# A change to a kernel

A Trainium2 kernel in Tile for eight cores. Each change is traced through the code before it is run; then its result is given, and at the end why.

## The inputs

From the reference program:

~~~python
D_MODEL = 1024
BATCH = 1
SEQ = 256
DEPTH = 2
N_A_LAYERS = DEPTH // 2
N_B_LAYERS = DEPTH - N_A_LAYERS
HEAD_DIM = 64
SB_HEADS = D_MODEL // HEAD_DIM
NSA_HEADS = D_MODEL // HEAD_DIM
NSA_KV_GROUPS = 4
NSA_HPG = NSA_HEADS // NSA_KV_GROUPS
CMP_LEN = 32
CMP_STRIDE = 16
CMP_HIDDEN = 256
SEL_LEN = 64
SEL_TOPK = 16
WINDOW = 512
D_FF = 4 * D_MODEL
ROPE_THETA = 500000.0
ROT_DIM = HEAD_DIM // 4
Q_BLOCK = 128
NORM_EPS = 1e-5
NEG = -1e30
FORCED_SCORE = 1e6
kernel_name = "yoco_stickbreaking_nsa_hybrid"
_drawn_inputs = setup_float32
def setup_float32(seed: int = 0) -> dict:
    key = jax.random.key(0)
    ks = jax.random.split(key, 16)
    f32 = jnp.float32
    def w(k, shape, fan_in):
        return jax.random.normal(k, shape, f32) * fan_in ** -0.5
    x = jax.random.normal(ks[0], (BATCH, SEQ, D_MODEL), f32)
    norm_gain = 1.0 + 0.02 * jax.random.normal(ks[1], (DEPTH, 2, D_MODEL), f32)
    sb_w_qkv = w(ks[2], (N_A_LAYERS, D_MODEL, 3 * SB_HEADS * HEAD_DIM), D_MODEL)
    sb_w_o = w(ks[3], (N_A_LAYERS, SB_HEADS * HEAD_DIM, D_MODEL), SB_HEADS * HEAD_DIM)
    kv_norm = 1.0 + 0.02 * jax.random.normal(ks[4], (D_MODEL,), f32)
    nsa_w_kv = w(ks[5], (D_MODEL, 3 * 2 * NSA_KV_GROUPS * HEAD_DIM), D_MODEL)
    cmp_pos = 0.1 * jax.random.normal(ks[6], (2, CMP_LEN, HEAD_DIM), f32)
    cmp_w1 = w(ks[7], (2, CMP_LEN * HEAD_DIM, CMP_HIDDEN), CMP_LEN * HEAD_DIM)
    cmp_w2 = w(ks[8], (2, CMP_HIDDEN, HEAD_DIM), CMP_HIDDEN)
    nsa_w_q = w(ks[9], (N_B_LAYERS, D_MODEL, NSA_HEADS * HEAD_DIM + 3 * NSA_HEADS), D_MODEL)
    nsa_gate_b = 0.1 * jax.random.normal(ks[10], (N_B_LAYERS, 3 * NSA_HEADS), f32)
    nsa_w_o = w(ks[11], (N_B_LAYERS, NSA_HEADS * HEAD_DIM, D_MODEL), NSA_HEADS * HEAD_DIM)
    mlp_w1 = w(ks[12], (DEPTH, D_MODEL, D_FF), D_MODEL)
    mlp_w2 = w(ks[13], (DEPTH, D_FF, D_MODEL), D_FF)
    final_norm = 1.0 + 0.02 * jax.random.normal(ks[14], (D_MODEL,), f32)
    return {"x": x, "norm_gain": norm_gain, "sb_w_qkv": sb_w_qkv, "sb_w_o": sb_w_o,
            "kv_norm": kv_norm, "nsa_w_kv": nsa_w_kv, "cmp_pos": cmp_pos, "cmp_w1": cmp_w1,
            "cmp_w2": cmp_w2, "nsa_w_q": nsa_w_q, "nsa_gate_b": nsa_gate_b, "nsa_w_o": nsa_w_o,
            "mlp_w1": mlp_w1, "mlp_w2": mlp_w2, "final_norm": final_norm}
def setup_float32(seed=0):
    import zlib
    import numpy as np
    out = dict(_drawn_inputs(seed))
    spreads = {}
    factors = {'kv_norm': 8.0, 'cmp_pos': 3.185, 'nsa_gate_b': 6.347, 'final_norm': 2.868}
    for name, (base, spread) in spreads.items():
        noise = np.random.default_rng([zlib.crc32(name.encode()), seed]).standard_normal(out[name].shape)
        drawn = base * np.exp(spread * noise) if base else spread * noise
        out[name] = __import__('jax').numpy.asarray(drawn.astype(out[name].dtype))
    for name, factor in factors.items():
        out[name] = (out[name] * factor).astype(out[name].dtype)
    return out
def setup_inputs():
    return {k: jnp.asarray(v).astype(jnp.bfloat16) for k, v in setup_float32(0).items()}
~~~

## The kernel

This version passes the check below. Lines that stand in the diff are not repeated here, as marked.

~~~python
import numpy as np
import ml_dtypes
import concourse.bass as bass
from contextlib import ExitStack
from concourse import mybir
BF = mybir.dt.bfloat16
F32 = mybir.dt.float32
AF = mybir.ActivationFunctionType
ALU = mybir.AluOpType
AX = mybir.AxisListType
GROUPS = [list(range(8))]
EPS = 1e-5
NEG = -1e30
ALL = ("core_a", "core_b", "hbm")
def input_shard_spec():
    return {
        "sb_w_o": (None, None, ALL),
        "nsa_w_o": (None, None, ALL),
# ... lines 19 to 31 stand in the diff
        if d < 8:
            perm[p + 8, p] = 1.0
        elif d < 16:
            perm[p - 8, p] = 1.0
    other = (i + 64) % 128
    n = np.arange(15)
# ... lines 38 to 45 stand in the diff
    for e in range(8):
        spread[e, 16 * e:16 * e + 16] = 1.0
# ... lines 48 to 56 stand in the diff
            where[key] = (at, at + a.shape[1])
            at += a.shape[1]
            parts.append(a)
        tables[name] = (np.concatenate(parts, axis=1).astype(np.float32).astype(ml_dtypes.bfloat16), where)
    ang = t[None, :] * (500000.0 ** (-np.arange(8) * 2.0 / 16))[:, None]
    cos = np.ones((128, 256))
    sin = np.zeros((128, 256))
    for p in range(128):
        d = p % 64
        if d < 16:
            cos[p] = np.cos(ang[d % 8])
            sin[p] = np.sin(ang[d % 8]) * (1.0 if d < 8 else -1.0)
# ... lines 69 to 83 stand in the diff
    P = es.enter_context(tc.psum_pool(name="psum", bufs=1))
    def one(name):
        return P.tile([128, 512], F32, tag="one", name=name, bufs=3)
    def two(name):
        return P.tile([128, 2, 512], F32, tag="two", name=name, bufs=2)
    mm = nc.tensor.matmul
    act = nc.scalar.activation
    dve = nc.vector
    pool = nc.gpsimd
    def halves(name, shape, dtype=BF):
        return [S.tile(shape, dtype, name=f"{name}_{t}") for t in range(2)]
    o_all = [halves(f"o_all{l}", [128, 8, 128]) for l in range(2)]
    h_all = [halves(f"h_all{l}", [128, 8, 128]) for l in range(3)]
    s_all = [S.tile([128, 8, 2], F32, name=f"s_all{l}") for l in range(3)]
    y_all = [halves(f"y_all{l}", [128, 8, 128]) for l in range(2)]
    f_all = halves("f_all", [128, 8, 128])
    shared = [t[:] for pair in (*o_all, *h_all, *y_all, s_all, f_all) for t in pair]
    cc = es.enter_context(tc.collective(replica_groups=GROUPS, shared_outs=shared, sems=19))
    sems = iter(cc.sems)
    def gather(dst, src, pat="R p f -> S p R f", **sizes):
        sem = next(sems)
        inc = cc.remote_dma_broadcast_einops(dst, src, remote_sem=sem, repeat=pat, sizes=sizes or None)
        cc.wait_inc(sem, inc, acquire=[dst])
    def a2a(dst, src, pat="R P S F -> S P R F"):
        sem = next(sems)
        inc = cc.remote_dma_broadcast_einops(dst, src, remote_sem=sem, rearrange=pat)
        cc.wait_inc(sem, inc, acquire=[dst])
    gate = [None]
    def dma(dst, src, eng=None):
        i = (eng or nc.sync).dma_start(out=dst, in_=src)
        if gate[0] is not None and eng is None:
            tc.add_manual_dep(
                i.ins, gate[0].ins.name,
                mybir.DependencyInfo(mybir.DependencyClass.Sync, mybir.DependencyReason.DATA),
                reason="keep bulk loads behind the exchange")
            gate[0] = None
        return i
    x_nat = halves("x_nat", [128, 1024])
    xv = ins["x"][0].rearrange("(t p) d -> p t d", p=128)
# ... lines 123 to 129 stand in the diff
    rows2 = W.tile([40, 128], BF, name="rows2")
    rows3 = W.tile([8, 128], BF, name="rows3")
    w_qkv = [[W.tile([128, 4, 128], BF, name=f"w_qkv{j}{h}") for h in range(2)] for j in range(3)]
    qkv_v = ins["sb_w_qkv"][0].rearrange("(h k p) (j c) -> p h k j c", p=128, j=3, h=2)
    x_sl = S.tile([128, 2, 128], BF, name="x_sl")
    w_o = [W.tile([128, 8, 128], BF, name=f"w_o{l}") for l in range(2)]
# ... lines 136 to 148 stand in the diff
    dma(cbt["b"][0][:], cbt["b"][1][:, :], nc.scalar)
    pid = nc.sync.partition_id()
    pid_dve = nc.vector.partition_id()
    grp = pid // 2
    nc.scalar.preload_act_table_set("natural_log_exp_and_others")
# ... lines 154 to 160 stand in the diff
        dma(w_2[l][h][:], ins["mlp_w2"][l].rearrange("(k p) f -> p k f", p=128)[:, h, :])
    kvv = ins["nsa_w_kv"].rearrange("(k p) (j g d) -> p k j g d", p=128, j=6, g=4)
    def load_kv(slot):
        s, half = divmod(slot, 2)
        jc = (0, 1, 2, 4, 3, 5)[slot]
        dma(w_kv[s][:, :, half * 64:(half + 1) * 64], kvv[:, :, jc, bass.ds(grp, 1), :].squeeze(2))
    nqv = ins["nsa_w_q"][0].rearrange("(k p) c -> p k c", p=128)
    c1v = ins["cmp_w1"].rearrange("c (l d) e -> c d l e", d=64)
    def load_c1(h):
        for c in range(2):
            dma(w_c1[h][c * 64:(c + 1) * 64, :, :], c1v[c, :, 8 * h:8 * h + 8, :])
    for h in range(2):
        load_qkv(0, h)
        load_qkv(1, h)
    for h in range(2):
        load_qkv(2, h)
    dma(x_sl[:], xv[:, :, bass.ds(pid * 128, 128)])
    load_wo(0, ins["sb_w_o"][0])
    for h in range(4):
        load_w1(0, h)
    dma(rows2[0:8, :], ins["kv_norm"].rearrange("(k p) -> k p", p=128))
# ... lines 182 to 187 stand in the diff
    def warm(n):
        for _ in range(n):
            mm(fill_p[:], fill_w[:, 0:128], fill_w[:], start=True, stop=True)
    EYE = S.tile([128, 128], BF, name="eye")[:]
    eye32 = S.tile([128, 128], F32, name="eye32")
    for e in (EYE, eye32[:]):
# ... lines 194 to 199 stand in the diff
    pool.memset(ones[:], 1.0)
    neg_ones = S.tile([128, 128], BF, name="neg_ones")
    pool.memset(neg_ones[:], -1.0)
    va = S.tile([128, 2, 2, 65], BF, name="va")
    pool.memset(va[:], 1.0)
    vcm = S.tile([15, 65], BF, name="vcm")
    pool.memset(vcm[:], 1.0)
# ... lines 207 to 212 stand in the diff
    ss = S.tile([128, 2], F32, name="ss")
    junk = T.tile([128, 1024], BF, name="junk")
    warm(N_START)
    pg = one("pg")
    mm(pg[:, 0:32], rows[:], EYE[0:32, 0:32], start=True, stop=True)
# ... lines 218 to 230 stand in the diff
            if t == 1 and b == 1:
# ... lines 232 to 260 stand in the diff
    for h in range(2):
        mm(z0[:, h, 0:128], EYE, C["m_strict"], start=True, stop=False)
    for h in range(2):
# ... lines 264 to 274 stand in the diff
        for lst, nm_, dt in ((zc, "zc", F32), (ez, "ez", F32), (lz, "lz", F32), (sp, "sp", BF), (at, "at", BF)):
            lst.append(S.tile(shape, dt, name=f"{nm_}{i}"))
    for i in range(3):
        dve.tensor_scalar(zc[i][:], zs[i], 80.0, None, op0=ALU.min)
        act(ez[i][:], zc[i][:], AF.Exp)
        act(lz[i][:], ez[i][:], AF.Ln, bias=1.0)
    pv = one("pv")
    for t in range(2):
        for k in range(8):
            mm(pv[:, t * 128:(t + 1) * 128], xT[t][:, k, :], w_qkv[2][k // 4][:, k % 4, :], start=k == 0, stop=k == 7)
    v_sb = halves("v_sb", [128, 128])
    warm(N_ATT)
    po = [two(f"po{t}") for t in range(2)]
    o_sb = halves("o_sb0", [128, 128])
    def attend(t, h):
        r = slice(64 * h, 64 * h + 64)
        for s in range(t + 1):
            a = at[0][:, h, :] if t == 0 else at[1 + h][:, s * 128:(s + 1) * 128]
# ... lines 293 to 298 stand in the diff
        else:
            z, p = z1[i - 1], sp[i]
            for s in range(2):
# ... lines 302 to 321 stand in the diff
            act(w, w, AF.Copy, scale=g)
        else:
            dve.tensor_scalar(w, w, g, None, op0=ALU.mult)
    def fold_w1(l, at_col):
        for k in range(8):
            fold(act if k // 2 == 3 else dve, w_1[l][k // 2][:, k % 2, :], at_col + k)
    fold_w1(0, 8)
    def send_sums(l, hs):
        sqs = halves(f"sqs{l}", [128, 128])
        ps = two(f"ps{l}")
        for t in range(2):
            act(sqs[t][:], hs[t][:], AF.Square)
            mm(ps[:, 0, t:t + 1], sqs[t][:], ones[:, 0:1], start=True, stop=True)
        s = S.tile([128, 2], F32, name=f"sums{l}")
        act(s[:], ps[:, 0, 0:2], AF.Copy)
        gather(s_all[l][:], s[:])
    def log_ms(l):
        tot = S.tile([128, 2], F32, name=f"tot{l}")
        dve.reduce_sum(tot[:], s_all[l][:].rearrange("p r t -> p t r"), axis=AX.X)
        lg = S.tile([128, 2], F32, name=f"lg{l}")
        act(lg[:], tot[:], AF.Ln, scale=1.0 / 1024, bias=eps_t[:])
        return lg
    def out_proj(l, src_all, res, hs, hres, dst):
        ph = [one(f"ph{l}{t}") for t in range(2)]
        ev = None
        for t in range(2):
            if res is None:
                mm(ph[t][:, 0:128], x_sl[:, t, :], EYE, start=True, stop=False)
        warm(N_WO)
        for t in range(2):
            for k in range(8):
                mm(ph[t][:, 0:128], w_o[l][:, k, :], src_all[t][:, k, :], start=res is not None and k == 0, stop=k == 7)
            if res is None:
                ev = dve.tensor_copy(hs[t][:], ph[t][:, 0:128])
            else:
                ev = dve.tensor_add(hs[t][:], ph[t][:, 0:128], res[t][:])
            gather(dst[t][:], hs[t][:])
        if hres is not None:
            for t in range(2):
                dve.tensor_copy(hres[t][:], ph[t][:, 0:128])
        return ev
    res1 = halves("res1", [128, 128], F32)
# ... lines 364 to 381 stand in the diff
        r2c = S.tile([128, 2], F32, name=f"r2c{l}")
        for t in range(2):
            for b in range(2):
                pu = one(f"pu{l}{t}{b}")
                for m in range(2):
                    for k in range(8):
                        mm(pu[:, m * 128:(m + 1) * 128], w_1[l][k // 2][:, k % 2, (2 * b + m) * 128:(2 * b + m + 1) * 128],
                           H[t][:, k, :], start=k == 0, stop=k == 7)
                u = T.tile([128, 256], F32, name="u")
                act(u[:], pu[:, 0:256], AF.Relu)
# ... lines 392 to 401 stand in the diff
                    mm(py[:], a[t][:, f, :], w_2[l][f][:, c * 512:(c + 1) * 512], start=f == 0, stop=f == 3)
# ... lines 403 to 422 stand in the diff
    warm(N_SUM)
    for t in range(2):
        for k in range(8):
# ... lines 426 to 440 stand in the diff
        load_w2(1, h)
    H = h_all[1]
    g_fin = S.tile([128, 128], F32, name="g_fin")
    pgf = two("pgf")
    mm(pgf[:, 0, 0:128], C["spread"][0:8, :], rows3[:], start=True, stop=True)
    act(g_fin[:], pgf[:, 0, 0:128], AF.Copy)
    warm(N_NSA)
    pKQ = [one(f"pKQ{t}") for t in range(2)]
    pC = one("pC")
    m1 = S.tile([128, 2, 256], BF, name="m1")
    m2 = S.tile([128, 2, 256], BF, name="m2")
    for t in range(2):
        tk = slice(t * 128, (t + 1) * 128)
# ... lines 454 to 460 stand in the diff
            dve.tensor_mul(m[:, :, tk], pKQ[t][:, 0:256].rearrange("p (a c) -> p a c", a=2),
                           cf[:, lo + t * 128:lo + t * 128 + 128].unsqueeze(1).to_broadcast([128, 2, 128]))
        if t == 0:
# ... lines 464 to 474 stand in the diff
    mm(prt[:, 0, :], C["perm"], m2[:].rearrange(kq), start=False, stop=True)
    mm(prt[:, 1, 0:256], C["swap"], m1[:, 0, :], start=True, stop=False)
    mm(prt[:, 1, 0:256], C["pswap"], m2[:, 0, :], start=False, stop=True)
    pVG = two("pVG")
    for t in range(2):
# ... lines 480 to 496 stand in the diff
                                 op0=ALU.mult, op1=ALU.add)
    for d in range(2):
        pool.tensor_copy(w_c2k[:, :, d, :], w_c2[:, 0, :, :])
    def hidden(ph, m):
# ... lines 501 to 511 stand in the diff
        for h in range(2):
# ... lines 513 to 522 stand in the diff
        dve.tensor_max(mx[:, :, 1:2], mx[:, :, 1:2], mx[:, :, 2:3])
        dve.tensor_scalar(n[:], mx[:, :, 0:2], -1.0, None, op0=ALU.mult)
        nm.append(n)
    pT = []
    def probs(b):
        n = nm[b]
        pX = two("pX")
        for h in range(2):
            mm(pX[:, h, 0:128], EYE, C["m_keyrow"], start=True, stop=False)
# ... lines 532 to 540 stand in the diff
            mm(pX[:, h, 256:384], n[:, h, 1:2].to_broadcast([128, 128]), EYE, start=False, stop=True)
        e = S.tile([128, 2, 384], BF, name=f"pT{b}")
# ... lines 543 to 560 stand in the diff
    he = S.tile([128, 2, 2, 15], F32, name="he")
# ... lines 562 to 577 stand in the diff
    for m in range(2):
        mm(pkc[0:15, 64:128], hid[:, 1, m, :], w_c2[:, 1, m, :], start=m == 0, stop=m == 1)
    kcm = S.tile([128, 15], BF, name="kcm")
    dve.tensor_copy(kcm[:], pkc[:, 0:15])
    dve.tensor_copy(vcm[:, 0:64], pkc[0:15, 64:128])
    pSc = [one(f"pSc{h}") for h in range(2)]
    for h in range(2):
        for t in range(2):
            mm(pSc[h][:, t * 16:t * 16 + 15], EYE, C["m_cmp_q"][:, t * 15:(t + 1) * 15], start=t == 0, stop=False)
# ... lines 587 to 592 stand in the diff
        dve.reduce_max(mxc[:, h, :], pSc[h][:, 0:32].rearrange("p (s k) -> p s k", s=2)[:, :, 0:15], axis=AX.X)
# ... lines 594 to 600 stand in the diff
        for h in range(2):
            mm(pXc[0:15, h, t * 128:(t + 1) * 128], nmc[:, h, t:t + 1].to_broadcast([128, 15]), EYE,
# ... lines 603 to 637 stand in the diff
    send_sums(2, hs3)
    H = h_all[2]
    def between1(t):
        dve.tensor_copy(hz[t][:].rearrange("p (k c) -> p k c", c=144)[:, :, 0:16], H[t][:, :, bass.ds(pid_dve * 16, 16)])
# ... lines 642 to 660 stand in the diff
        fo = S.tile([128, 128], BF, name=f"fo{t}")
        dve.scalar_tensor_tensor(fo[:], fin[t][:, 0:128], fs[:], g_fin[:], op0=ALU.mult, op1=ALU.mult)
        gather(f_all[t][:], fo[:], "R (e p) f -> S (R p) e f", p=16)
    for t in range(2):
        dma(out[0][t * 128:(t + 1) * 128, :], f_all[t][:].rearrange("p e f -> p (e f)"), (nc.sync, nc.scalar)[t])
~~~

## The check

Each version is built for the chip and then run in the instruction-level simulator with its race detector on. The run must end, and the outputs must be finite and agree with the reference within bounds. A version can fail by a data race, a semaphore race, a deadlock, NaN or inf, wrong values, a read of memory that it has not written, or a refusal by the build. The simulator fills memory that was never written with NaN and refuses most reads of bytes that still belong to an earlier tile. Tile gives a tile its slot at its first write; tiles of one tag take their slots in the order in which the code first writes them, while other ready work may be reordered; a deadlock over slots is found when the kernel is built.

## Change 1, to the kernel above

~~~diff
--- before.py
+++ after.py
@@ -19,13 +19,11 @@
         "mlp_w1": (None, None, ALL),
         "mlp_w2": (None, ALL, None),
     }
-N_START, N_QKV, N_ATT, N_WO, N_UP, N_SUM, N_NSA, N_FIN = 5, 0, 2, 2, 2, 2, 2, 2
+N_START, N_PX, N_QKV, N_ATT, N_WO, N_UP, N_SUM, N_NSA, N_FIN = 3, 3, 1, 3, 5, 4, 4, 4, 0
 def const_tables():
     i = np.arange(128)
-    eye = np.eye(128)
     tri_neg = np.where(i[:, None] >= i[None, :], -1.0, 0.0)
     m_strict = np.where(i[:, None] >= i[None, :], NEG, 0.0)
-    m_keyrow = np.where(i[:, None] > i[None, :], NEG, 0.0)
     perm = np.zeros((128, 128))
     for p in range(128):
         d = p % 64
@@ -38,8 +36,7 @@
     t = np.arange(256)
     m_cmp = np.where(16 * n[None, :] + 31 <= t[:, None], 0.0, NEG)
     m_cmp_q = np.concatenate([m_cmp[:128], m_cmp[128:]], axis=1)
-    m_cmp_t = np.zeros((128, 256))
-    m_cmp_t[:15] = m_cmp.T
+    m_cmp_t = m_cmp.T
     place = np.zeros((128, 240))
     place[i, 112 + i % 16] = 1.0
     spread = np.zeros((128, 128))
@@ -48,9 +45,9 @@
     tables = {}
     for name, group in (
         ("b", (("tri_neg", tri_neg), ("m_strict", m_strict))),
-        ("c", (("m_keyrow", m_keyrow), ("m_qrow", m_keyrow.T), ("perm", perm), ("swap", eye[:, other]),
-               ("pswap", perm[:, other]), ("m_cmp_q", m_cmp_q), ("m_cmp_t", m_cmp_t), ("place", place),
-               ("spread", spread))),
+        ("c", (("perm", perm), ("pswap", perm[:, other]), ("m_cmp_q", m_cmp_q))),
+        ("d", (("m_cmp_t", m_cmp_t),)),
+        ("e", (("place", place), ("spread", spread))),
     ):
         at, where, parts = 0, {}, []
         for key, a in group:
@@ -69,15 +66,14 @@
     some = np.ones((128, 2))
     some[:, 0] = i >= 31
     same = np.where(i[:, None] % 16 == i[None, :] % 16, 1.0, 0.0)
-    f32 = np.concatenate([cos, sin, some, same], axis=1).astype(np.float32)
-    return tables, f32
+    return tables, np.concatenate([cos, sin, some], axis=1).astype(np.float32), same.astype(np.float32)
 def kernel(tc, ins, outs):
     with ExitStack() as es:
         es.enter_context(tc.manual_schedule())
         build(es, tc, ins, outs[0])
 def build(es, tc, ins, out):
     nc = tc.nc
-    tables, f32_np = const_tables()
+    tables, f32_np, same_np = const_tables()
     W = es.enter_context(tc.sbuf_pool(name="weights", bufs=1))
     S = es.enter_context(tc.sbuf_pool(name="state", bufs=1))
     T = es.enter_context(tc.sbuf_pool(name="temps", bufs=2))
@@ -123,7 +119,7 @@
     C = {}
     cbt = {}
     for name, (a, where) in tables.items():
-        cbt[name] = (W.tile([128, a.shape[1]], BF, name="cb_" + name), nc.inline_tensor(a, name="tab_" + name))
+        cbt[name] = (W.tile(list(a.shape), BF, name="cb_" + name), nc.inline_tensor(a, name="tab_" + name))
         for key, (lo, hi) in where.items():
             C[key] = cbt[name][0][:, lo:hi]
     rows = W.tile([32, 128], BF, name="rows")
@@ -136,13 +132,16 @@
     w_1 = [[W.tile([128, 2, 512], BF, name=f"w_1{l}{h}") for h in range(4)] for l in range(2)]
     w_2 = [[W.tile([128, 1024], BF, name=f"w_2{l}{h}") for h in range(4)] for l in range(2)]
     w_kv = [W.tile([128, 8, 128], BF, name=f"w_kv{s}") for s in range(3)]
-    w_qg = W.tile([128, 8, 176], BF, name="w_qg")
+    w_q = W.tile([128, 8, 128], BF, name="w_q")
+    w_g = W.tile([128, 8, 48], BF, name="w_g")
     w_c1 = [W.tile([128, 8, 256], BF, name=f"w_c1{h}") for h in range(4)]
     w_c2 = W.tile([128, 2, 2, 64], BF, name="w_c2")
     w_c2k = W.tile([128, 2, 2, 64], BF, name="w_c2k")
     gate_b = W.tile([128, 48], BF, name="gate_b")
     cf = W.tile([128, f32_np.shape[1]], F32, name="cf")
     c_f32 = nc.inline_tensor(f32_np, name="tab_f32")
+    same = W.tile([128, 128], F32, name="same")
+    c_same = nc.inline_tensor(same_np, name="tab_same")
     dma(x_nat[0][:], xv[:, 0, :])
     dma(rows[:], ins["norm_gain"].rearrange("l j (k p) -> (l j k) p", p=128), nc.scalar)
     dma(x_nat[1][:], xv[:, 1, :], nc.scalar)
@@ -154,7 +153,7 @@
     def load_qkv(j, h):
         dma(w_qkv[j][h][:], qkv_v[:, h, :, j, bass.ds(pid * 128, 128)])
     def load_wo(l, src):
-        dma(w_o[l][:], src.rearrange("(k p) c -> p k c", p=128))
+        dma(w_o[l][:], src.rearrange("(p k) c -> p k c", p=128))
     def load_w1(l, h):
         dma(w_1[l][h][:], ins["mlp_w1"][l].rearrange("(k p) f -> p k f", p=128)[:, 2 * h:2 * h + 2, :])
     def load_w2(l, h):
@@ -182,6 +181,8 @@
     for c in range(2):
         dma(rows2[8:40, c * 64:(c + 1) * 64], ins["cmp_pos"][c])
     dma(rows3[:], ins["final_norm"].rearrange("(k p) -> k p", p=128))
+    dma(cbt["d"][0][:], cbt["d"][1][:, :])
+    load_w2(0, 0)
     fill_w = S.tile([128, 512], BF, name="fill_w")
     dve.memset(fill_w[:], 0.0)
     fill_p = P.tile([128, 512], F32, tag="fill", name="fill_p", bufs=1)
@@ -194,6 +195,9 @@
         pool.memset(e, 0.0)
         pool.affine_select(out=e, in_=e, compare_op=ALU.not_equal, fill=1.0, base=0,
                            pattern=[[-1, 128]], channel_multiplier=1)
+    C["m_keyrow"] = S.tile([128, 128], BF, name="m_keyrow")[:]
+    C["m_qrow"] = S.tile([128, 128], BF, name="m_qrow")[:]
+    C["swap"] = S.tile([128, 128], BF, name="swap")[:]
     eps_t = S.tile([128, 1], F32, name="eps_t")
     pool.memset(eps_t[:], EPS)
     ones = S.tile([128, 128], BF, name="ones")
@@ -207,6 +211,14 @@
     hz = halves("hz", [128, 1152])
     for t in range(2):
         pool.memset(hz[t][:], 0.0)
+    for name, sign in (("m_keyrow", 1), ("m_qrow", -1)):
+        pool.memset(C[name], 0.0)
+        pool.affine_select(out=C[name], in_=C[name], compare_op=ALU.is_ge, fill=NEG, base=0,
+                           pattern=[[sign, 128]], channel_multiplier=-sign)
+    pool.memset(C["swap"], 0.0)
+    for base in (64, -64):
+        pool.affine_select(out=C["swap"], in_=C["swap"], compare_op=ALU.not_equal, fill=1.0, base=base,
+                           pattern=[[-1, 128]], channel_multiplier=1)
     g_col = S.tile([128, 40], F32, name="g_col")
     kv_c = S.tile([128, 288], BF, name="kv_c")
     xT = halves("xT", [128, 8, 128])
@@ -218,13 +230,9 @@
     dve.tensor_copy(g_col[:, 0:32], pg[:, 0:32])
     for t in range(2):
         act(junk[:], x_nat[t][:], AF.Square, accum_out=ss[:, t:t + 1])
-    lnx = S.tile([128, 2], F32, name="lnx")
-    act(lnx[:], ss[:], AF.Ln, scale=1.0 / 1024, bias=eps_t[:])
-    rx = S.tile([128, 2], F32, name="rx")
-    act(rx[:], lnx[:], AF.Exp, scale=-0.5)
     for t in range(2):
         for b in range(2):
-            px = one("px")
+            px = one("px") if t == 0 else two("px")[:, 0, :]
             for k in range(4):
                 mm(px[:, k * 128:(k + 1) * 128], x_nat[t][:, (4 * b + k) * 128:(4 * b + k + 1) * 128], EYE,
                    start=k == 0, stop=k == 3)
@@ -232,29 +240,33 @@
                 for k in range(4):
                     act(xT[t][:, 4 + k, :], px[:, k * 128:(k + 1) * 128], AF.Copy, scale=g_col[:, 4 + k:5 + k])
             else:
-                dve.tensor_mul(xT[t][:, 4 * b:4 * b + 4, :], px[:].rearrange("p (k c) -> p k c", k=4),
+                dve.tensor_mul(xT[t][:, 4 * b:4 * b + 4, :], px[:, 0:512].rearrange("p (k c) -> p k c", k=4),
                                g_col[:, 4 * b:4 * b + 4].unsqueeze(2).to_broadcast([128, 4, 128]))
+    lnx = S.tile([128, 2], F32, name="lnx")
+    act(lnx[:], ss[:], AF.Ln, scale=1.0 / 1024, bias=eps_t[:])
+    rx = S.tile([128, 2], F32, name="rx")
+    act(rx[:], lnx[:], AF.Exp, scale=-0.5)
     Rx = S.tile([128, 2, 256], F32, name="Rx")
     def spread_rows(cols, p):
         for t in range(2):
             mm(p[:, t * 128:(t + 1) * 128], cols[:, t:t + 1].to_broadcast([128, 128]), eye32[:], start=True, stop=True)
-    pqk = two("pqk")
+    warm(N_PX)
+    pqk = [one(f"pqk{t}") for t in range(2)]
     for hh in range(2):
         for j in range(2):
             for k in range(4):
                 for t in range(2):
-                    mm(pqk[:, j, t * 128:(t + 1) * 128], w_qkv[j][hh][:, k, :], xT[t][:, 4 * hh + k, :],
-                       start=hh == 0 and k == 0 and t == 0, stop=hh == 1 and k == 3 and t == 1)
+                    mm(pqk[t][:, j * 128:(j + 1) * 128], w_qkv[j][hh][:, k, :], xT[t][:, 4 * hh + k, :],
+                       start=hh == 0 and k == 0 and j == 0, stop=hh == 1 and k == 3 and j == 1)
         if hh == 0:
             prx = one("prx")
             spread_rows(rx, prx)
             act(Rx[:, 0, :], prx[:, 0:256], AF.Copy, scale=0.125)
             act(Rx[:, 1, :], prx[:, 0:256], AF.Copy)
             warm(N_QKV)
-    qT = S.tile([128, 256], BF, name="qT")
-    kT = S.tile([128, 256], BF, name="kT")
-    dve.tensor_mul(qT[:], pqk[:, 0, 0:256], Rx[:, 0, :])
-    dve.tensor_mul(kT[:], pqk[:, 1, 0:256], Rx[:, 1, :])
+    qk = halves("qk", [128, 2, 128])
+    for t in range(2):
+        dve.tensor_mul(qk[t][:], pqk[t][:, 0:256].rearrange("p (j c) -> p j c", j=2), Rx[:, :, t * 128:(t + 1) * 128])
     z0 = two("z0")
     z1 = [one(f"z1{h}") for h in range(2)]
     zs = [z0[:, :, 0:128], z1[0][:, 0:256], z1[1][:, 0:256]]
@@ -264,11 +276,11 @@
         mm(z1[h][:, 128:256], EYE, C["m_strict"], start=True, stop=False)
     for h in range(2):
         r = slice(64 * h, 64 * h + 64)
-        mm(z0[:, h, 0:128], kT[r, 0:128], qT[r, 0:128], start=False, stop=True)
+        mm(z0[:, h, 0:128], qk[0][r, 1, :], qk[0][r, 0, :], start=False, stop=True)
     for s in range(2):
         for h in range(2):
             r = slice(64 * h, 64 * h + 64)
-            mm(z1[h][:, s * 128:(s + 1) * 128], kT[r, s * 128:(s + 1) * 128], qT[r, 128:256], start=False, stop=s == 1)
+            mm(z1[h][:, s * 128:(s + 1) * 128], qk[s][r, 1, :], qk[1][r, 0, :], start=False, stop=s == 1)
     zc, ez, lz, sp, at = [], [], [], [], []
     for i in range(3):
         shape = [128, 2, 128] if i == 0 else [128, 256]
@@ -293,6 +305,8 @@
             mm(po[t][r, 0, 0:128], v_sb[s][:, r], a, start=s == 0, stop=s == t)
     for i in range(3):
         dve.tensor_max(sp[i][:], lz[i][:], zs[i])
+        if i < 2:
+            dve.tensor_scalar(v_sb[i][:], pv[:, i * 128:(i + 1) * 128], rx[:, i:i + 1], None, op0=ALU.mult)
         if i == 0:
             for h in range(2):
                 mm(z0[:, h, 0:128], C["tri_neg"], sp[0][:, h, :], start=False, stop=True, skip_group_check=True)
@@ -302,20 +316,18 @@
                 mm(z[:, s * 128:(s + 1) * 128], C["tri_neg"], p[:, s * 128:(s + 1) * 128], start=False, stop=False,
                    skip_group_check=True)
             mm(z[:, 0:128], neg_ones[:], p[:, 128:256], start=False, stop=True, skip_group_check=True)
-        if i < 2:
-            act(v_sb[i][:], pv[:, i * 128:(i + 1) * 128], AF.Copy, scale=rx[:, i:i + 1])
         act(at[i][:], zs[i], AF.Exp)
-        if i == 0:
-            for h in range(2):
-                attend(0, h)
-            dve.tensor_copy(o_sb[0][:], po[0][:, 0, 0:128])
-            gather(o_all[0][0][:], o_sb[0][:])
-        else:
-            attend(1, i - 1)
+        warm(1)
+    for h in range(2):
+        attend(0, h)
+    dve.tensor_copy(o_sb[0][:], po[0][:, 0, 0:128])
+    gather(o_all[0][0][:], o_sb[0][:], "R (p k) f -> S (R p) k f", k=8)
+    for h in range(2):
+        attend(1, h)
     gate[0] = dve.tensor_copy(o_sb[1][:], po[1][:, 0, 0:128])
-    gather(o_all[0][1][:], o_sb[1][:])
-    load_w2(0, 0)
+    gather(o_all[0][1][:], o_sb[1][:], "R (p k) f -> S (R p) k f", k=8)
     load_w2(0, 1)
+    load_w2(0, 2)
     def fold(eng, w, col):
         g = g_col[:, col:col + 1]
         if eng is act:
@@ -364,18 +376,18 @@
     hs1 = halves("hs1", [128, 128])
     gate[0] = out_proj(0, o_all[0], None, hs1, res1, h_all[0])
     send_sums(0, hs1)
-    load_w2(0, 2)
     load_w2(0, 3)
     for s in range(6):
         load_kv(s)
-    dma(w_qg[:, :, 0:128], nqv[:, :, bass.ds(pid * 128, 128)])
-    dma(w_qg[:, :, 128:176], nqv[:, :, 1024:1072])
+    dma(w_q[:], nqv[:, :, bass.ds(pid * 128, 128)])
     dma(cbt["c"][0][:], cbt["c"][1][:, :])
     dma(cf[:], c_f32[:, :])
     pg = two("pg2")
     mm(pg[:, 0, 0:40], rows2[:], EYE[0:40, 0:40], start=True, stop=True)
     dve.tensor_copy(g_col[:, 32:40], pg[:, 0, 0:8])
     dve.tensor_copy(kv_c[:, 256:288], pg[:, 0, 8:40])
+    g_bf = S.tile([128, 40], BF, name="g_bf")
+    dve.tensor_copy(g_bf[:], g_col[:])
     def mlp(l, H, between):
         warm(N_UP)
         a = [S.tile([128, 4, 128], BF, name=f"a_up{l}{t}") for t in range(2)]
@@ -392,10 +404,11 @@
                 dve.tensor_mul(a[t][:, 2 * b:2 * b + 2, :].rearrange("p a c -> p (a c)"), u[:], u[:])
             if t == 0:
                 act(r2c[:], log_ms(2 * l)[:], AF.Exp, scale=-1.0)
+                between(0)
+        between(1)
         y = halves(f"y_sb{l}", [128, 1024])
         ev = None
         for t in range(2):
-            between(t)
             for c in range(2):
                 py = one(f"py{l}{t}{c}")
                 for f in range(4):
@@ -403,20 +416,27 @@
                 if c == 0:
                     act(y[t][:, 0:512], py[:], AF.Copy, scale=r2c[:, t:t + 1])
                 else:
-                    ev = dve.tensor_scalar(y[t][:, 512:1024], py[:], r2c[:, t:t + 1], None, op0=ALU.mult)
+                    ea = act(y[t][:, 512:768], py[:, 0:256], AF.Copy, scale=r2c[:, t:t + 1])
+                    ev = dve.tensor_scalar(y[t][:, 768:1024], py[:, 256:512], r2c[:, t:t + 1], None, op0=ALU.mult)
+                    tc.declare_no_dep(ev.ins, ea.ins, reason="the two pieces are disjoint")
             if l == 0:
                 a2a(y_all[0][t][:], y[t][:].rearrange("p (s f) -> p s f", s=8))
             else:
                 a2a(y_all[1][t][:].rearrange("p a b -> p (a b)"), y[t][:], "R (S p) f -> S (R p) f")
         return ev
     def fold_kv(s):
-        for k in range(8):
-            fold(dve, w_kv[s][:, k, :], 32 + k)
+        if s == 0:
+            for k in range(8):
+                fold(dve, w_kv[0][:, k, :], 32 + k)
+        else:
+            for k in range(0, 8, 2):
+                pool.tensor_mul(w_kv[1][:, k:k + 2, :], w_kv[1][:, k:k + 2, :],
+                                g_bf[:, 32 + k:34 + k].unsqueeze(2).to_broadcast([128, 2, 128]))
     gate[0] = mlp(0, h_all[0], fold_kv)
-    load_c1(0)
-    fold_kv(2)
+    dma(w_g[:], nqv[:, :, 1024:1072])
+    dve.tensor_mul(w_kv[2][:], w_kv[2][:], g_bf[:, 32:40].unsqueeze(2).to_broadcast([128, 8, 128]))
     for k in range(8):
-        fold(act, w_qg[:, k, :], 16 + k)
+        fold(act, w_q[:, k, :], 16 + k)
     hs2 = halves("hs2", [128, 128])
     res2 = halves("res2", [128, 128], F32)
     psm = [one(f"psm{t}") for t in range(2)]
@@ -426,15 +446,18 @@
             mm(psm[t][:, 0:128], y_all[0][t][:, k, :], EYE, start=k == 0, stop=k == 7)
         ev = dve.tensor_add(hs2[t][:], psm[t][:, 0:128], res1[t][:])
         gather(h_all[1][t][:], hs2[t][:])
+        warm(1)
     gate[0] = ev
     send_sums(1, hs2)
     for t in range(2):
         dve.tensor_add(res2[t][:], psm[t][:, 0:128], res1[t][:])
-    for h in range(1, 4):
+    for h in range(4):
         load_c1(h)
     dma(gate_b[:], ins["nsa_gate_b"][0:1, :].to_broadcast([128, 48]))
     dma(w_c2[:], ins["cmp_w2"].rearrange("c (m p) d -> p c m d", p=128))
     load_wo(1, ins["nsa_w_o"][0])
+    dma(cbt["e"][0][:], cbt["e"][1][:, :])
+    dma(same[:], c_same[:, :])
     for h in range(4):
         load_w1(1, h)
     for h in range(4):
@@ -454,7 +477,7 @@
         for k in range(8):
             mm(pKQ[t][:, 0:128], w_kv[1][:, k, :], H[t][:, k, :], start=k == 0, stop=k == 7)
         for k in range(8):
-            mm(pKQ[t][:, 128:256], w_qg[:, k, 0:128], H[t][:, k, :], start=k == 0, stop=k == 7)
+            mm(pKQ[t][:, 128:256], w_q[:, k, :], H[t][:, k, :], start=k == 0, stop=k == 7)
         for k in range(8):
             mm(pC[:, tk], w_kv[0][:, k, :], H[t][:, k, :], start=k == 0, stop=k == 7)
         for m, lo in ((m1, 0), (m2, 256)):
@@ -464,11 +487,13 @@
             lg = log_ms(1)
             rcol = S.tile([128, 2], F32, name="rcol")
             act(rcol[:], lg[:], AF.Exp, scale=-0.5)
-            pr = two("pr")
-            spread_rows(rcol, pr[:, 0, :])
-            RR = S.tile([128, 3, 256], F32, name="RR")
-            act(RR[:, 0, :], pr[:, 0, 0:256], AF.Copy)
-            act(RR[:, 1, :], pr[:, 0, 0:256], AF.Copy, scale=0.125)
+            for k in range(8):
+                fold(act, w_g[:, k, :], 16 + k)
+    pr = two("pr")
+    spread_rows(rcol, pr[:, 0, :])
+    RR = S.tile([128, 2, 256], F32, name="RR")
+    act(RR[:, 0, :], pr[:, 0, 0:256], AF.Copy)
+    act(RR[:, 1, :], pr[:, 0, 0:256], AF.Copy, scale=0.125)
     prt = two("prt")
     kq = "p a c -> p (a c)"
     mm(prt[:, 0, :], EYE, m1[:].rearrange(kq), start=True, stop=False)
@@ -480,17 +505,19 @@
         for k in range(8):
             mm(pVG[:, 0, t * 256:t * 256 + 128], H[t][:, k, :], w_kv[2][:, k, :], start=k == 0, stop=k == 7)
         for k in range(8):
-            mm(pVG[:, 0, t * 256 + 128:t * 256 + 176], H[t][:, k, :], w_qg[:, k, 128:176], start=k == 0, stop=k == 7)
+            mm(pVG[:, 0, t * 256 + 128:t * 256 + 176], H[t][:, k, :], w_g[:, k, :], start=k == 0, stop=k == 7)
     rot = S.tile([128, 2, 256], BF, name="rot")
     kswap = S.tile([128, 256], BF, name="kswap")
     qc = S.tile([128, 256], BF, name="qc")
-    dve.tensor_mul(rot[:].rearrange(kq), prt[:, 0, :], RR[:, 0:2, :].rearrange(kq))
+    dve.tensor_mul(rot[:].rearrange(kq), prt[:, 0, :], RR[:].rearrange(kq))
+    dve.tensor_mul(kv_c[:, 0:256], pC[:, 0:256], RR[:, 0, :])
     dve.tensor_mul(kswap[:], prt[:, 1, 0:256], RR[:, 0, :])
-    dve.tensor_mul(kv_c[:, 0:256], pC[:, 0:256], RR[:, 0, :])
     krot, qrot = rot[:, 0, :], rot[:, 1, :]
     for t in range(2):
         act(va[:, t, :, 0:64], pVG[:, 0, t * 256:t * 256 + 128].rearrange("p (b d) -> p b d", b=2), AF.Copy,
             scale=rcol[:, t:t + 1])
+    for t in range(2):
+        dve.tensor_mul(qc[:, t * 128:(t + 1) * 128], pKQ[t][:, 128:256], RR[:, 1, t * 128:(t + 1) * 128])
     gx = S.tile([128, 2, 48], F32, name="gx")
     for t in range(2):
         dve.scalar_tensor_tensor(gx[:, t, :], pVG[:, 0, t * 256 + 128:t * 256 + 176], rcol[:, t:t + 1], gate_b[:],
@@ -501,11 +528,11 @@
         for l in range(32):
             for c in range(2):
                 r = slice(64 * c, 64 * c + 64)
-                mm(ph[:, c, m * 32:m * 32 + 17], w_c1[l // 8][r, l % 8, m * 128:(m + 1) * 128],
+                mm(ph[c][:, m * 32:m * 32 + 17], w_c1[l // 8][r, l % 8, m * 128:(m + 1) * 128],
                    kv_c[r, l:l + 257:16], start=l == 0, stop=l == 31)
     rr = [slice(64 * h, 64 * h + 64) for h in range(2)]
-    def keys(b, h):
-        return krot if b == h else kswap
+    def keys(g):
+        return kswap if g else krot
     nm = []
     def scores(b):
         pS = two("pS")
@@ -513,10 +540,10 @@
             mm(pS[:, h, 0:128], EYE, C["m_qrow"], start=True, stop=False)
             mm(pS[:, h, 256:384], EYE, C["m_qrow"], start=False, stop=False)
         for h in range(2):
-            mm(pS[:, h, 0:128], qrot[rr[h], 0:128], keys(b, h)[rr[h], 0:128], start=False, stop=False)
+            mm(pS[:, h, 0:128], qrot[rr[h], 0:128], keys(b)[rr[h], 0:128], start=False, stop=False)
             for s in range(2):
                 mm(pS[:, h, 128 + s * 128:256 + s * 128], qrot[rr[h], 128:256],
-                   keys(b, h)[rr[h], s * 128:(s + 1) * 128], start=False, stop=s == 1)
+                   keys(b)[rr[h], s * 128:(s + 1) * 128], start=False, stop=s == 1)
         mx = T.tile([128, 2, 3], F32, name="mx")
         dve.reduce_max(mx[:], pS[:, :, 0:384].rearrange("p h (s k) -> p h s k", s=3), axis=AX.X)
         n = T.tile([128, 2, 2], BF, name="nm")
@@ -532,9 +559,9 @@
             mm(pX[:, h, 256:384], EYE, C["m_keyrow"], start=False, stop=False)
         for h in range(2):
             for t in range(2):
-                mm(pX[:, h, t * 128:(t + 1) * 128], keys(b, h)[rr[h], 0:128], qrot[rr[h], t * 128:(t + 1) * 128],
+                mm(pX[:, h, t * 128:(t + 1) * 128], keys(b)[rr[h], 0:128], qrot[rr[h], t * 128:(t + 1) * 128],
                    start=False, stop=False)
-            mm(pX[:, h, 256:384], keys(b, h)[rr[h], 128:256], qrot[rr[h], 128:256], start=False, stop=False)
+            mm(pX[:, h, 256:384], keys(b)[rr[h], 128:256], qrot[rr[h], 128:256], start=False, stop=False)
         for h in range(2):
             mm(pX[:, h, 0:128], n[:, h, 0:1].to_broadcast([128, 128]), EYE, start=False, stop=False)
             mm(pX[:, h, 128:256], n[:, h, 1:2].to_broadcast([128, 128]), EYE, start=False, stop=False)
@@ -543,18 +570,13 @@
         act(e[:], pX[:, :, 0:384], AF.Exp)
         pT.append(e)
     scores(0)
-    for t in range(2):
-        dve.tensor_mul(qc[:, t * 128:(t + 1) * 128], pKQ[t][:, 128:256], RR[:, 1, t * 128:(t + 1) * 128])
     scores(1)
+    ph = [one(f"phid{c}") for c in range(2)]
+    hidden(ph, 0)
+    hidden(ph, 1)
     ge = S.tile([128, 2, 48], F32, name="ge")
     dve.tensor_scalar(gx[:], gx[:], -1.0, 80.0, op0=ALU.mult, op1=ALU.min)
     act(ge[:], gx[:], AF.Exp)
-    probs(0)
-    dve.tensor_scalar(ge[:], ge[:], 1.0, None, op0=ALU.add)
-    ph = two("phid")
-    hidden(ph, 0)
-    hidden(ph, 1)
-    phv = ph[:, :, 0:64].rearrange("p c (m n) -> p c m n", m=2)
     posb = S.tile([128, 2, 2], F32, name="posb")
     hx = S.tile([128, 2, 2, 15], F32, name="hx")
     hy = S.tile([128, 2, 2, 15], F32, name="hy")
@@ -562,16 +584,23 @@
     hid = S.tile([128, 2, 2, 15], BF, name="hid")
     k0 = 2.0 * float(np.sqrt(2.0 / np.pi))
     k1 = k0 * 0.044715
-    dve.tensor_copy(posb[:], phv[:, :, :, 16])
-    dve.tensor_add(hx[:], phv[:, :, :, 0:15], posb[:].unsqueeze(3).to_broadcast([128, 2, 2, 15]))
+    phv = [p[:, 0:64].rearrange("p (m n) -> p m n", m=2) for p in ph]
+    for c in range(2):
+        dve.tensor_copy(posb[:, c, :], phv[c][:, :, 16])
+    for c in range(2):
+        dve.tensor_add(hx[:, c, :, :], phv[c][:, :, 0:15], posb[:, c, :].unsqueeze(2).to_broadcast([128, 2, 15]))
     dve.tensor_mul(hy[:], hx[:], hx[:])
     dve.scalar_tensor_tensor(hy[:], hy[:], k0 / k1, hx[:], op0=ALU.add, op1=ALU.mult)
     dve.tensor_scalar(hy[:], hy[:], -80.0 / k1, None, op0=ALU.max)
     act(he[:], hy[:], AF.Exp, scale=-k1)
+    probs(0)
+    probs(1)
+    dve.tensor_scalar(ge[:], ge[:], 1.0, None, op0=ALU.add)
+    dve.reciprocal(ge[:], ge[:])
+    dve.tensor_scalar(ge[:, 0, 0:16], ge[:, 0, 0:16], cf[:, 512:513], None, op0=ALU.mult)
     dve.tensor_scalar(he[:], he[:], 1.0, None, op0=ALU.add)
     dve.reciprocal(he[:], he[:])
     dve.tensor_mul(hid[:], he[:], hx[:])
-    probs(1)
     pkc = one("pkc")
     for m in range(2):
         mm(pkc[:, 0:15], w_c2k[:, m, :, :].rearrange("p a d -> p (a d)"), hid[:, 0, m, :], start=m == 0, stop=m == 1)
@@ -587,6 +616,7 @@
     for t in range(2):
         for h in range(2):
             mm(pSc[h][:, t * 16:t * 16 + 15], qc[rr[h], t * 128:(t + 1) * 128], kcm[rr[h], :], start=False, stop=t == 1)
+    warm(1)
     mxc = S.tile([128, 2, 2], F32, name="mxc")
     nmc = S.tile([128, 2, 2], BF, name="nmc")
     for h in range(2):
@@ -594,7 +624,7 @@
     dve.tensor_scalar(nmc[:], mxc[:], -1.0, None, op0=ALU.mult)
     pXc = two("pXc")
     for h in range(2):
-        mm(pXc[0:15, h, 0:256], EYE[0:15, 0:15], C["m_cmp_t"][0:15, :], start=True, stop=False)
+        mm(pXc[0:15, h, 0:256], EYE[0:15, 0:15], C["m_cmp_t"], start=True, stop=False)
     for h in range(2):
         mm(pXc[0:15, h, 0:256], kcm[rr[h], :], qc[rr[h], :], start=False, stop=False)
     for t in range(2):
@@ -603,35 +633,34 @@
                start=False, stop=t == 1)
     pCc = S.tile([15, 2, 256], BF, name="pCc")
     act(pCc[:], pXc[0:15, :, 0:256], AF.Exp)
-    pov = [one(f"pov{t}") for t in range(2)]
+    pov = two("pov")
     o_sb1 = halves("o_sb1", [128, 128])
     for t in range(2):
-        for b in range(2):
+        for g in range(2):
             for h in range(2):
+                b = h if g == 0 else 1 - h
                 o = (2 + 2 * b + h) * 65
                 for s in range(t + 1):
-                    mm(pov[t][:, o:o + 65], pT[b][:, h, (t + s) * 128:(t + s + 1) * 128], va[:, s, b, :],
+                    mm(pov[:, t, o:o + 65], pT[g][:, h, (t + s) * 128:(t + s + 1) * 128], va[:, s, b, :],
                        start=s == 0, stop=s == t)
-    for t in range(2):
-        for h in range(2):
-            mm(pov[t][:, h * 65:h * 65 + 65], pCc[:, h, t * 128:(t + 1) * 128], vcm[:], start=True, stop=True)
-    of, pv_, den = [], [], []
-    for t in range(2):
-        pv_.append(pov[t][:, 0:390].rearrange("p (b h d) -> p b h d", b=3, h=2))
-        den.append(S.tile([128, 3, 2], F32, name=f"den{t}"))
-        of.append(S.tile([128, 3, 2, 64], BF, name=f"of{t}"))
-    for t in range(2):
-        dve.tensor_mul(den[t][:], pv_[t][:, :, :, 64],
-                       ge[:, t, :].rearrange("p (b h) -> p b h", b=3)[:, :, bass.ds(pid_dve * 2, 2)])
-        dve.reciprocal(den[t][:], den[t][:])
-        if t == 0:
-            dve.tensor_scalar(den[0][:, 0, :], den[0][:, 0, :], cf[:, 512:513], None, op0=ALU.mult)
-        dve.tensor_mul(of[t][:], pv_[t][:, :, :, 0:64], den[t][:].unsqueeze(3).to_broadcast([128, 3, 2, 64]))
+    warm(1)
+    for t in range(2):
+        for h in range(2):
+            mm(pov[:, t, h * 65:h * 65 + 65], pCc[:, h, t * 128:(t + 1) * 128], vcm[:], start=True, stop=True)
+    warm(2)
+    pv_ = pov[:, :, 0:390].rearrange("p t (b h d) -> p t b h d", b=3, h=2)
+    den = S.tile([128, 2, 3, 2], F32, name="den")
+    dve.reciprocal(den[:], pv_[:, :, :, :, 64])
+    dve.tensor_mul(den[:], den[:], ge[:].rearrange("p t (b h) -> p t b h", b=3)[:, :, :, bass.ds(pid_dve * 2, 2)])
+    for t in range(2):
+        of = S.tile([128, 3, 2, 64], BF, name=f"of{t}")
+        dve.tensor_mul(of[:], pv_[:, t, :, :, 0:64], den[:, t, :, :].unsqueeze(3).to_broadcast([128, 3, 2, 64]))
         oT = one(f"oT{t}")
         for b in range(3):
-            mm(oT[:, 0:128], of[t][:, b, :, :].rearrange("p h d -> p (h d)"), EYE, start=b == 0, stop=b == 2)
+            mm(oT[:, 0:128], of[:, b, :, :].rearrange("p h d -> p (h d)"), EYE, start=b == 0, stop=b == 2)
         act(o_sb1[t][:], oT[:, 0:128], AF.Copy)
-        gather(o_all[1][t][:], o_sb1[t][:])
+        gather(o_all[1][t][:], o_sb1[t][:], "R (p k) f -> S (R p) k f", k=8)
+        warm(1)
     fold_w1(1, 24)
     hs3 = halves("hs3", [128, 128])
     out_proj(1, o_all[1], res2, hs3, None, h_all[2])
@@ -642,19 +671,18 @@
     mlp(1, H, between1)
     fin = [one(f"fin{t}") for t in range(2)]
     fj = S.tile([128, 128], F32, name="fj")
-    for t in range(2):
+    warm(N_FIN)
+    for t in range(2):
+        ya = y_all[1][t][:].rearrange("p a b -> p (a b)")
         for k in range(8):
             mm(fin[t][:, 0:128], hz[t][:, k * 128:(k + 1) * 128], EYE, start=k == 0, stop=False)
-    warm(N_FIN)
-    for t in range(2):
-        ya = y_all[1][t][:].rearrange("p a b -> p (a b)")
         for e in range(8):
             mm(fin[t][:, 0:128], C["place"][:, 112 - 16 * e:240 - 16 * e], ya[:, e * 128:(e + 1) * 128],
                start=False, stop=e == 7)
         fss = S.tile([128, 1], F32, name=f"fss{t}")
         act(fj[:], fin[t][:, 0:128], AF.Square, accum_out=fss[:])
         pf = two(f"pf{t}")
-        mm(pf[:, 0, 0:1], cf[:, 514:642], fss[:], start=True, stop=True)
+        mm(pf[:, 0, 0:1], same[:], fss[:], start=True, stop=True)
         fs = S.tile([128, 1], F32, name=f"fs{t}")
         act(fs[:], pf[:, 0, 0:1], AF.Ln, scale=1.0 / 1024, bias=eps_t[:])
         act(fs[:], fs[:], AF.Exp, scale=-0.5)
~~~

### Trace

1. Hunks in the diff's order.
 - Warm counts: nine names, nine values.
 - Tables: `m_cmp_t` becomes [15, 256] in its own table "d", "place"/"spread" go to "e", and the masks and `swap` are built on GpSimd. `same` leaves `cf`, which becomes 514 columns wide.
 - `load_wo` becomes `(p k)`, and the three o_all gathers become `"R (p k) f -> S (R p) k f"`.
 - `w_qg` is split into `w_q` and `w_g`.
 - `px` for t=1 uses tag "two". `pqk` becomes two "one" tiles, and `qk[t]` replaces `qT`/`kT`.
 - `v_sb` moves to VectorE, and the attends move after the loop.
 - `mlp`: `between` moves, and the second half of y is split between ScalarE and VectorE with `declare_no_dep`.
 - `fold_kv(1)` moves to GpSimd with `g_bf`.
 - NSA: `pr` is placed later, `keys(g)` is new, `phid` becomes two "one" tiles, `pov` becomes one "two" tile, and the gate is inverted early.
 - Tail: `same`, and a reordered fin.

2. Do the generated masks equal the old ones? `m_keyrow`: sign 1 gives the value j - p, kept where it is >= 0, so j < p gets NEG; the old table has NEG where i > j, the same. `m_qrow`: p - j, so j > p gets NEG, the transpose. `swap`: p - j + 64 = 0 gives j = p + 64, and base -64 gives j = p - 64, which is `eye[:, other]`. All are memset first, and no kept table writes those names.

3. Does the output projection still pair features? `w_o[p, k]` holds row 8p + k. Source partition 8p + k of core R lands at partition 16R + p, slot k, whose weight row is 8(16R + p) + k = 128R + 8p + k. First: R=0, p=0, k=0 gives row 0; middle: R=3, p=5, k=2 gives 426 on both sides; last: 1023. Both layers use the new form. How the helper lowers the strided source partition is not printed; `f_all` already splits its partition axis through the same helper.

4. `pqk`: in the bank of `pqk[t]`, the first write is hh=0, j=0, k=0 with start, clearing the bank. The j=1 columns then meet clear bits and overwrite; hh=1 accumulates. Index 0 of `Rx` holds 0.125, so `qk[t][:, 0, :]` is q and index 1 is k, as the z matmuls use them. `z1[h]` reads `qk[s]` for keys and `qk[1]` for queries, correct.

5. Can the slots cycle? Tag "one" (3 slots): pg, px, px, pqk0, pqk1, prx, z1, z1, pv, ph0, ph1. Each eviction waits on a reader whose own inputs precede it. Tag "two" (2 slots): px, px, z0, po0, po1, where po1 waits for z0's last Exp, issued before the attends. Later, pgf, pr, prt, pVG, pS, pS, pX, pX, pXc, pov alternate; prt waits for pgf's copy, and pVG for the two RR copies. phid0 and phid1 follow pKQ0, pKQ1 and pC, whose last readers (`qc`, `kv_c`) now stand before `scores`. No cycle appears.

6. Are the moved weights written before use? `w_2[0]` pieces 0, 1, 2, 3 are all loaded. `w_g` is loaded after mlp(0), then folded by `g_col` 16..23 before pVG. `g_bf` is copied after columns 32:40 arrive. `w_kv[1]` is folded on GpSimd entirely in SBUF, a legal place. `w_kv[2]` is folded by one VectorE multiply. "d", "e" and `same` are loaded before first use, and `cf[:, 512:513]` is within 514 columns.

7. Does `keys(g)` keep heads and branches together? g=0 reads krot in row half h, branch h; g=1 reads kswap, branch 1 - h. `b = h if g == 0 else 1 - h` picks the same `va` branch and column `(2 + 2*b + h) * 65`. Each pov group finishes its s loop before another start clears bits in that bank, and the data survive the clear. The gate is 1/(1+e), zeroed in its first 16 columns for t=0 where `some` is 0. Multiplying it by the reciprocal of column 64 gives the old quotient.

8. `hidden`: `ph[c]` puts the two row tiles (c=0 and c=1) in separate banks; m=1's start comes after m=0 is complete. Columns 16 and 0:15 are read per c. This closes.

9. The y split in `mlp`: `ea = act(y[t][:, 512:768], py[:, 0:256], ...)` and `ev = dve.tensor_scalar(y[t][:, 768:1024], py[:, 256:512], ...)`. Do these share a bank? `py` is `one(...)`, [128, 512] fp32 = 2048 bytes, exactly one bank, all four quadrants. The y ranges are disjoint, but the two reads touch one bank from two engines. The Trainium skill's PSUM page says any two different engines on one bank × quadrant collide, read against read included, even at disjoint columns.

10. What orders them? Tile would serialise a same-bank pair of two engines within a tensor, but the next line is `tc.declare_no_dep(ev.ins, ea.ins, reason="the two pieces are disjoint")`, which names exactly this pair. Other edges: both wait for the f=3 matmul of py c=1. `ea` also follows the c=0 copy on ScalarE; `ev` uses `r2c` and VectorE's queue only. For t=0, c=1, ScalarE's c=0 copy of 512 columns takes about 0.6 µs beside four 512-column matmuls of about 0.86 µs warm, so both engines can be free when the last matmul ends. For t=1 the picture repeats, and so it does in mlp(1). No semaphore, shared operand or later reader puts `ea` before `ev`; the a2a waits for both but does not order them. The gap stays open in all four trips.

11. After that place: `fin` accumulates per t in its own bank, fine. The gather count is unchanged, so 19 semaphores still suffice. The later `den` reciprocal reads two banks with one engine after all pov writes, and nothing else reads pov meanwhile.

12. Weighing: slots, masks, layouts and first writes all close. What remains is the unordered ScalarE and VectorE pair in the py bank, first met in mlp(0) at t=0, c=1; its disjointness holds for bytes, not for the bank. The forecast is a race report on that bank, with doubt only over whether the detector counts two reads.

Verdict before the run: it fails with a data race (chance of passing: 40 in 100).

### Result

The version failed with a data race.

~~~text
concourse.bass_interp.WorkerRaceCondition: Worker process crashed during simulation: 1 (exit code 1), 2 (exit code 1), 4 (exit code 1), 5 (exit code 1), 6 (exit code 1), 7 (exit code 1), 8 (exit code 1)
Worker 1 raised bass_rust.PsumBankConflict: PSUM bank conflict (core 0): DVE READ(py001_623) and the earlier Activation READ(py001_623) both use PSUM bank 2, partitions 0-31, and nothing orders them: the earlier instruction is Activation instruction #35 and engine DVE is only synchronized with Activation instructions through #33. Two engines may not access one 2048-byte PSUM bank within the same 32-partition quadrant at the same time, reads included and whether or not their bytes overlap (here partitions 0-127 on Activation and 0-127 on DVE): the bank is one single-ported RAM per partition and [cut]
Prior Instruction I-628 : ACT Activation wait:S[PE_88]>=206 out=[dt.bfloat16@y_sb0_0_615_set+512:[[1024, 128], [1, 256]]] in=[dt.float32@py001_623_set:[[512, 128], [1, 256]], 0, dt.float32@r2c0_517_set:[[2, 128], [1, 1]], 0] func=ActivationFunctionType.Copy  update:S[Activation_88]++1 layer=timed_kernel
Current Instruction I-629 : DVE TensorScalarPtr wait:S[PE_88]>=206 out=[dt.bfloat16@y_sb0_0_615_set+768:[[1024, 128], [1, 256]]] in=[dt.float32@py001_623_set+256:[[512, 128], [1, 256]], dt.float32@r2c0_517_set:[[2, 128], [1, 1]]] op0=AluOpType.mult reverse0=False op1=AluOpType.bypass reverse1=False apply_transpose=False is_tensor_scalar_addr=False is_scalar_tensor_tensor=False is_tensor_tensor_scan=False negate_second_output=False  update:S[DVE_88]++1 layer=timed_kernel
Prior Instruction Traceback:
File "kernel.py", line 73, in kernel_
~~~

## Trying a fix

Steps 9 and 10 found this. `ea` is I-628, Activation instruction #35; `ev` is I-629, which DVE issues synchronized only through #33. Both read `py001_623`, bank 2: mlp(0), t=0, c=1. The `declare_no_dep` line is the fault; removing it restores Tile's ordering in all four trips.

~~~diff
--- before.py
+++ after.py
@@ -417,7 +417,6 @@
                     act(y[t][:, 0:512], py[:], AF.Copy, scale=r2c[:, t:t + 1])
                 else:
-                    ea = act(y[t][:, 512:768], py[:, 0:256], AF.Copy, scale=r2c[:, t:t + 1])
+                    act(y[t][:, 512:768], py[:, 0:256], AF.Copy, scale=r2c[:, t:t + 1])
                     ev = dve.tensor_scalar(y[t][:, 768:1024], py[:, 256:512], r2c[:, t:t + 1], None, op0=ALU.mult)
-                    tc.declare_no_dep(ev.ins, ea.ins, reason="the two pieces are disjoint")
             if l == 0:
                 a2a(y_all[0][t][:], y[t][:].rearrange("p (s f) -> p s f", s=8))
~~~

Without the declaration, Tile makes the VectorE read wait for the ScalarE read of the same bank, while the split between the engines stays. The new edge only points back in program order, so it closes no cycle, and no slot, byte or semaphore count changes. The run stopped inside mlp(0), so the reworked NSA part and tail are still unproven; the trace found them sound, which leaves a modest risk. Chance of passing: 88 in 100.

The patched version passed the check.

The run confirms that, with the declaration gone, Tile orders the pair and the rest of the kernel passes; the patched version was not run on a chip. The patch cures the fault. Both engines still share the second half of y, but their reads no longer overlap, which the declaration was there to allow. No other declaration of this kind is printed. Dropping the name `ea` changes nothing in the program.

## Why change 1 failed

The rule stands in the message and in the Trainium skill's PSUM page: two engines may not use one bank and quadrant at once, reads and disjoint columns included. Before the change VectorE alone read the c=1 tile, so no second reader existed to be ordered.

A chip can be harmed where the two reads overlap in time: the skill measured ScalarE-read with VectorE-read raising `PSUM_COLLISION` on every execute of its overlapping streams, and colliding readers mostly getting wrong data.

The trace in hindsight. The forecast of the trace was right. Steps 9 and 10 decided it, and they hold: one full bank, two engines, and a declaration on exactly that pair.

Step 12's "doubt only over whether the detector counts two reads" is settled: it does.

Step 3 left the helper's lowering of the strided source partition unprinted; the patched version keeps the new layouts and passes the check.

To carry over. When a change drops the dependency between two engines' accesses to one PSUM tile, reads included, check that the two pieces lie in different banks (or quadrants), not merely in different columns, or that something else orders the two accesses.
